# A change to a kernel

A Trainium2 kernel in Tile for eight cores. Each change is traced through the code before it is run; then its result is given, and at the end why.

## The reference

~~~python
import math
import jax, jax.numpy as jnp
from jax import lax
import numpy as np
D_MODEL = 1024
BATCH = 1
SEQ = 1024
DEPTH = 1
HEAD_DIM = 64
N_ATTN_HEADS = 8
ATTN_WIDTH = N_ATTN_HEADS * HEAD_DIM
LRU_WIDTH = D_MODEL - ATTN_WIDTH
N_LRU_BLOCKS = 8
LRU_BLOCK = LRU_WIDTH // N_LRU_BLOCKS
MIX_WIDTH = ATTN_WIDTH + LRU_WIDTH
IN_WIDTH = 3 * ATTN_WIDTH + 2 * LRU_WIDTH
CONV_WIDTH = 4
LRU_C = 8.0
D_FF = 4 * D_MODEL
BLOCK_Q = 128
EPS = 1e-6
kernel_name = 'hymba_style_rglru_stickbreaking_block'
def rms_norm(x, g):
    xf = x.astype(jnp.float32)
    y = xf * lax.rsqrt(jnp.mean(xf * xf, axis=-1, keepdims=True) + EPS)
    return (y * g.astype(jnp.float32)).astype(x.dtype)
def causal_depthwise_conv(u, w, b):
    S = u.shape[1]
    up = jnp.pad(u, ((0, 0), (CONV_WIDTH - 1, 0), (0, 0)))
    out = b
    for k in range(CONV_WIDTH):
        out = out + up[:, k:k + S] * w[k]
    return out
def _linear_rec_combine(left, right):
    a1, b1 = left
    a2, b2 = right
    return a1 * a2, a2 * b1 + b2
def rg_lru(u, w_rg, b_rg, w_ig, b_ig, lam):
    B, S, _ = u.shape
    ub = u.reshape(B, S, N_LRU_BLOCKS, LRU_BLOCK)
    r = jax.nn.sigmoid(jnp.einsum('bsnc,ncd->bsnd', ub, w_rg) + b_rg.reshape(N_LRU_BLOCKS, LRU_BLOCK))
    i = jax.nn.sigmoid(jnp.einsum('bsnc,ncd->bsnd', ub, w_ig) + b_ig.reshape(N_LRU_BLOCKS, LRU_BLOCK))
    r = r.reshape(B, S, LRU_WIDTH).astype(jnp.float32)
    i = i.reshape(B, S, LRU_WIDTH).astype(jnp.float32)
    log_a = -LRU_C * r * jax.nn.softplus(-lam.astype(jnp.float32))
    a = jnp.exp(log_a)
    mult = jnp.sqrt(-jnp.expm1(2.0 * log_a))
    bterm = mult * (i * u.astype(jnp.float32))
    _, h = lax.associative_scan(_linear_rec_combine, (a, bterm), axis=1)
    return h.astype(u.dtype)
def stick_breaking_attention(q, k, v):
    S = q.shape[1]
    scale = 1.0 / math.sqrt(HEAD_DIM)
    qf = q.astype(jnp.float32)
    kf = k.astype(jnp.float32)
    vf = v.astype(jnp.float32)
    outs = []
    for blk in range(S // BLOCK_Q):
        q0 = blk * BLOCK_Q
        end = q0 + BLOCK_Q
        z = jnp.einsum('bqhd,bkhd->bhqk', qf[:, q0:end], kf[:, :end]) * scale
        qpos = q0 + jnp.arange(BLOCK_Q)[:, None]
        kpos = jnp.arange(end)[None, :]
        mask = kpos < qpos
        log_one_minus = jnp.where(mask, jax.nn.log_sigmoid(-z), 0.0)
        suffix = lax.cumsum(log_one_minus, axis=3, reverse=True) - log_one_minus
        log_w = jax.nn.log_sigmoid(z) + suffix
        w = jnp.where(mask, jnp.exp(log_w), 0.0)
        outs.append(jnp.einsum('bhqk,bkhd->bqhd', w, vf[:, :end]))
    return jnp.concatenate(outs, axis=1).astype(v.dtype)
def hybrid_mixer(h, w_in, conv_w, conv_b, w_rg, b_rg, w_ig, b_ig, lam, q_norm_g, k_norm_g, w_out):
    B, S, _ = h.shape
    proj = h @ w_in
    q, k, v, xl, gl = jnp.split(proj, [ATTN_WIDTH, 2 * ATTN_WIDTH, 3 * ATTN_WIDTH, 3 * ATTN_WIDTH + LRU_WIDTH], axis=-1)
    q = rms_norm(q.reshape(B, S, N_ATTN_HEADS, HEAD_DIM), q_norm_g)
    k = rms_norm(k.reshape(B, S, N_ATTN_HEADS, HEAD_DIM), k_norm_g)
    v = v.reshape(B, S, N_ATTN_HEADS, HEAD_DIM)
    attn = stick_breaking_attention(q, k, v).reshape(B, S, ATTN_WIDTH)
    xl = causal_depthwise_conv(xl, conv_w, conv_b)
    lru = rg_lru(xl, w_rg, b_rg, w_ig, b_ig, lam) * jax.nn.gelu(gl)
    return jnp.concatenate([attn, lru], axis=-1) @ w_out
def sq_relu_mlp(h, w_up, w_down):
    return jnp.square(jax.nn.relu(h @ w_up)) @ w_down
def setup_float32(seed: int = 0) -> dict:
    key = jax.random.key(0)
    ks = jax.random.split(key, 17)
    f32 = jnp.float32
    nrm = lambda kk, shape, s: jax.random.normal(kk, shape, f32) * s
    a0 = jax.random.uniform(ks[10], (DEPTH, LRU_WIDTH), f32, minval=0.9, maxval=0.999)
    return {
        'x': jax.random.normal(ks[0], (BATCH, SEQ, D_MODEL), f32),
        'norm1_g': 1.0 + nrm(ks[1], (DEPTH, D_MODEL), 0.02),
        'w_in': nrm(ks[2], (DEPTH, D_MODEL, IN_WIDTH), D_MODEL ** -0.5),
        'conv_w': nrm(ks[3], (DEPTH, CONV_WIDTH, LRU_WIDTH), CONV_WIDTH ** -0.5),
        'conv_b': nrm(ks[4], (DEPTH, LRU_WIDTH), 0.01),
        'w_rg': nrm(ks[5], (DEPTH, N_LRU_BLOCKS, LRU_BLOCK, LRU_BLOCK), LRU_BLOCK ** -0.5),
        'b_rg': nrm(ks[6], (DEPTH, LRU_WIDTH), 0.01),
        'w_ig': nrm(ks[7], (DEPTH, N_LRU_BLOCKS, LRU_BLOCK, LRU_BLOCK), LRU_BLOCK ** -0.5),
        'b_ig': nrm(ks[8], (DEPTH, LRU_WIDTH), 0.01),
        'lru_lambda': jnp.log(a0) - jnp.log1p(-a0),
        'q_norm_g': 1.0 + nrm(ks[11], (DEPTH, HEAD_DIM), 0.02),
        'k_norm_g': 1.0 + nrm(ks[12], (DEPTH, HEAD_DIM), 0.02),
        'w_out': nrm(ks[13], (DEPTH, MIX_WIDTH, D_MODEL), MIX_WIDTH ** -0.5),
        'norm2_g': 1.0 + nrm(ks[14], (DEPTH, D_MODEL), 0.02),
        'w_up': nrm(ks[15], (DEPTH, D_MODEL, D_FF), D_MODEL ** -0.5),
        'w_down': nrm(ks[16], (DEPTH, D_FF, D_MODEL), D_FF ** -0.5),
    }
def reference_float32(x, norm1_g, w_in, conv_w, conv_b, w_rg, b_rg, w_ig, b_ig, lru_lambda, q_norm_g, k_norm_g, w_out, norm2_g, w_up, w_down):
    for l in range(DEPTH):
        h = rms_norm(x, norm1_g[l])
        x = x + hybrid_mixer(h, w_in[l], conv_w[l], conv_b[l], w_rg[l], b_rg[l], w_ig[l], b_ig[l],
                             lru_lambda[l], q_norm_g[l], k_norm_g[l], w_out[l])
        h = rms_norm(x, norm2_g[l])
        x = x + sq_relu_mlp(h, w_up[l], w_down[l])
    return x
_drawn_inputs = setup_float32
def setup_float32(seed=0):
    import zlib
    import numpy as np
    out = dict(_drawn_inputs(seed))
    spreads = {}
    factors = {'norm1_g': 4.154,
     'conv_b': 5.414,
     'b_rg': 33.672,
     'b_ig': 31.594,
     'q_norm_g': 8.0,
     'k_norm_g': 8.0,
     'norm2_g': 9.248}
    for name, (base, spread) in spreads.items():
        noise = np.random.default_rng([zlib.crc32(name.encode()), seed]).standard_normal(out[name].shape)
        drawn = base * np.exp(spread * noise) if base else spread * noise
        out[name] = __import__('jax').numpy.asarray(drawn.astype(out[name].dtype))
    for name, factor in factors.items():
        out[name] = (out[name] * factor).astype(out[name].dtype)
    return out
def setup_inputs():
    return {k: jnp.asarray(v).astype(jnp.bfloat16) for k, v in setup_float32(0).items()}
def reference(**inputs):
    out = reference_float32(**{k: v.astype(jnp.float32) for k, v in inputs.items()})
    return jax.tree.map(lambda v: v.astype(jnp.bfloat16), out)
~~~

## The kernel

This version passes the check below.

~~~python
from contextlib import ExitStack
import concourse.bass as bass
import concourse.tile as tile
from concourse import replica_groups as rg
from concourse import mybir
F32 = mybir.dt.float32
BF16 = mybir.dt.bfloat16
ALU = mybir.AluOpType
ACT = mybir.ActivationFunctionType
AX = mybir.AxisListType
_N_CORES = 8
EPS = 1e-6
ALL = ("core_a", "core_b", "hbm")
def input_shard_spec():
    return {
        "conv_w": (None, None, ALL),
        "conv_b": (None, ALL),
        "b_rg": (None, ALL),
        "b_ig": (None, ALL),
        "lru_lambda": (None, ALL),
        "w_rg": (None, ALL, None, None),
        "w_ig": (None, ALL, None, None),
        "w_out": (None, None, "hbm"),
        "w_up": (None, None, "hbm"),
        "w_down": (None, "hbm", None),
    }
def rev(ap):
    a = [list(d) for d in ap.ap]
    step, num = a[-1]
    a[-1] = [-step, num]
    return bass.AP(tensor=ap.tensor, offset=ap.offset + step * (num - 1), ap=a)
def kernel(tc, ins, outs):
    nc = tc.nc
    out = outs[0][0]
    x = ins["x"][0]
    w_in = ins["w_in"][0]
    w_out = ins["w_out"][0]
    w_up = ins["w_up"][0]
    w_down = ins["w_down"][0]
    V, S, G, T, Y = nc.vector, nc.scalar, nc.gpsimd, nc.tensor, nc.sync
    with ExitStack() as es:
        cst = es.enter_context(tc.sbuf_pool(name="cst", bufs=1))
        l1 = es.enter_context(tc.sbuf_pool(name="l1", bufs=1))
        wk = es.enter_context(tc.sbuf_pool(name="wk", bufs=2))
        sm = es.enter_context(tc.sbuf_pool(name="sm", bufs=2))
        ps = es.enter_context(tc.psum_pool(name="ps", bufs=2))
        pid_y = Y.partition_id()
        es.enter_context(tc.manual_schedule())
        S.preload_act_table_set("sigmoid_and_others")
        hT = [[cst.tile([128, 8, 64, 4], BF16, name=f"hT{c}{b}") for b in range(2)] for c in range(2)]
        mixr = [cst.tile([128, 8, 128], BF16, name=f"mixr{c}") for c in range(2)]
        wz = l1.tile([128, 512], BF16, tag="fin", name="wz")
        V.memset(wz[:], 0.0)
        ident = cst.tile([128, 128], BF16, name="ident")
        mask = cst.tile([128, 128], BF16, name="mask")
        G.memset(ident[:], 1.0)
        G.memset(mask[:], 0.0)
        G.affine_select(out=ident[:], in_=ident[:], pattern=[[-1, 128]], compare_op=ALU.is_equal, fill=0.0, base=0, channel_multiplier=1)
        G.affine_select(out=mask[:], in_=mask[:], pattern=[[-1, 128]], compare_op=ALU.is_gt, fill=-1e30, base=0, channel_multiplier=1)
        mhalf = cst.tile([128, 4], F32, name="mhalf")
        V.memset(mhalf[:], -0.5)
        Ib = []
        for b in range(2):
            t = cst.tile([128, 1025], F32, name=f"I{b}")
            V.memset(t[:, 1024:1025], 1.0)
            Ib.append(t)
        X = [cst.tile([128, 259], BF16, name=f"X{c}") for c in range(2)]
        V.memset(X[0][64:128, 0:3], 0.0)
        wrg = cst.tile([128, 128], BF16, name="wrg")
        wig = cst.tile([128, 128], BF16, name="wig")
        V.memset(wrg[:], 0.0)
        V.memset(wig[:], 0.0)
        xown = l1.tile([128, 1024], BF16, tag="x2b", name="xown")
        for c in range(2):
            Y.dma_start(out=xown[c * 64:(c + 1) * 64, :], in_=x[bass.ds(pid_y * 64 + c * 512, 64), :])
        prow1 = cst.tile([8, 128], BF16, name="prow1")
        Y.dma_start(out=prow1[:], in_=ins["norm1_g"][0].rearrange("(r c) -> r c", c=128))
        win = cst.tile([128, 8, 5, 64], BF16, name="win")
        w_in_v = w_in.rearrange("(k p) c -> p k c", p=128)
        for j in (3, 4, 0, 1, 2):
            Y.dma_start(out=win[:, :, j, :], in_=w_in_v[:, :, bass.ds(pid_y * 64 + j * 512, 64)])
        def dup(ap):
            r = ap.shape[0]
            return ap.unsqueeze(1).to_broadcast([r, 2, 64])
        prow = cst.tile([18, 128], BF16, name="prow")
        def prd(a, b):
            return prow[a:b, :].rearrange("r (h c) -> r h c", h=2)
        for r, nm in ((12, "conv_b"), (13, "b_rg"), (14, "b_ig"), (15, "lru_lambda"), (16, "q_norm_g"), (17, "k_norm_g")):
            G.dma_start(out=prd(r, r + 1), in_=dup(ins[nm][:, :]))
        Y.dma_start(out=prd(8, 12), in_=dup(ins["conv_w"][0]))
        own = (pid_y % 2) * 512
        half = [own, 512 - own]
        for e in range(2):
            Y.dma_start(out=prow[4 * e:4 * e + 4, :], in_=ins["norm2_g"][0, bass.ds(half[e], 512)].rearrange("(r c) -> r c", c=128))
        for t, nm in ((wrg, "w_rg"), (wig, "w_ig")):
            for h in range(2):
                Y.dma_start(out=t[h * 64:(h + 1) * 64, h * 64:(h + 1) * 64], in_=ins[nm][0, 0])
        res = [[t[:].rearrange("p r t k -> p r (t k)") for t in hc] for hc in hT]
        x2s = [[cst.tile([128, 256], BF16, name=f"x2s{c}{q}") for q in range(2)] for c in range(2)]
        dns = [cst.tile([128, 512], BF16, name=f"dns{c}") for c in range(2)]
        shared = [t[:] for t in hT[0] + hT[1] + mixr + x2s[0] + x2s[1] + dns]
        cc = es.enter_context(tc.collective(replica_groups=[list(range(8))], shared_outs=shared, sems=16))
        sems = list(cc.sems)
        def warm(n, nm, tag="z"):
            t = ps.tile([128, 512], F32, tag=tag, name=nm)
            for _ in range(n):
                T.matmul(t[:], lhsT=wz[:, 0:128], rhs=wz[:], start=True, stop=True)
        warm(8, "warm0")
        ss = cst.tile([128, 4], F32, name="ss")
        jk = [sm.tile([128, 512], BF16, tag="sq", name=f"jk{b}") for b in range(2)]
        S.activation(jk[0][:], xown[:, 0:512], ACT.Square, accum_out=ss[:, 0:1])
        V.scalar_tensor_tensor(out=jk[1][:], in0=xown[:, 512:1024], scalar=1.0, in1=xown[:, 512:1024], op0=ALU.mult, op1=ALU.mult, accum_out=ss[:, 1:2])
        V.tensor_tensor(out=ss[:, 2:3], in0=ss[:, 0:1], in1=ss[:, 1:2], op=ALU.add)
        V.tensor_scalar(out=ss[:, 2:3], in0=ss[:, 2:3], scalar1=1.0 / 1024, scalar2=EPS, op0=ALU.mult, op1=ALU.add)
        G.tensor_tensor(out=ss[:, 3:4], in0=ss[:, 2:3], in1=mhalf[:, 0:1], op=ALU.pow)
        dg = cst.tile([128, 128], BF16, name="dg")
        V.tensor_scalar(out=dg[:], in0=ident[:], scalar1=ss[:, 3:4], scalar2=None, op0=ALU.mult)
        hown = l1.tile([128, 2, 2, 64, 4], BF16, tag="h2", name="hown")
        hps = [ps.tile([128, 4, 2, 64], F32, tag="mm", bufs=3, name=f"hps{b}") for b in range(2)]
        for k in range(8):
            T.matmul(hps[k // 4][:, k % 4].rearrange("p c t -> p (c t)"), lhsT=xown[:, k * 128:(k + 1) * 128], rhs=dg[:], start=True, stop=True)
        pp1_ps = ps.tile([128, 8], BF16, tag="ms", bufs=1, name="pp1_ps")
        T.transpose(pp1_ps[:], prow1[:], ident[0:8, 0:8])
        warm(4, "warm1")
        pp_ps = ps.tile([128, 18], BF16, tag="ms", bufs=1, name="pp_ps")
        T.transpose(pp_ps[:], prow[:], ident[0:18, 0:18])
        warm(4, "warm2")
        for c in range(2):
            for b in range(2):
                if c == 0:
                    V.tensor_copy(out=hown[:, c, b, :, 0:2], in_=hps[b][:, 0:2, c, :].rearrange("p k t -> p t k"))
                    S.copy(hown[:, c, b, :, 2:4], hps[b][:, 2:4, c, :].rearrange("p k t -> p t k"))
                elif b == 0:
                    V.tensor_copy(out=hown[:, c, b], in_=hps[b][:, :, c, :].rearrange("p k t -> p t k"))
                else:
                    S.copy(hown[:, c, b], hps[b][:, :, c, :].rearrange("p k t -> p t k"))
                inc = cc.remote_dma_broadcast_einops(hT[c][b][:].rearrange("p r t k -> p r (t k)"), hown[:, c, b].rearrange("p t k -> p (t k)"), remote_sem=sems[[0, 12, 1, 13][2 * c + b]], repeat="R p f -> S p R f")
                cc.wait_inc(sems[[0, 12, 1, 13][2 * c + b]], inc, acquire=[hT[c][b][:]])
        scr2 = cst.tile([128, 4], F32, name="scr2")
        scr3 = cst.tile([1, 4], BF16, name="scr3")
        scr = cst.tile([1, 8], BF16, name="scr")
        xo = [cst.tile([128, 512], BF16, name=f"xo{c}") for c in range(2)]
        wo = cst.tile([128, 8, 512], BF16, name="wo")
        wu = cst.tile([128, 8, 2048], BF16, name="wu")
        wd = cst.tile([128, 16, 1024], BF16, name="wd")
        def load_wu(n, *es):
            for e in es or range(2):
                Y.dma_start(out=wu[:, 4 * e:4 * e + 4, n * 512:(n + 1) * 512], in_=w_up[bass.ds(half[e], 512), n * 512:(n + 1) * 512].rearrange("(k p) f -> p k f", p=128))
        def load_wd(e, q):
            Y.dma_start(out=wd[:, 8 * q:8 * q + 8, e * 512:(e + 1) * 512], in_=w_down[q * 1024:(q + 1) * 1024, bass.ds(half[e], 512)].rearrange("(m p) d -> p m d", p=128))
        def late_weights():
            Y.dma_start(out=scr2[64:65, 0:1], in_=carry[64:65, 1:2])
            load_wu(2, 1)
        def last_weights():
            Y.dma_start(out=scr3[:], in_=live["h2", 0][0:1, 0, 0:4])
            load_wu(3)
            for e in (1, 0):
                for q in range(2):
                    load_wd(e, q)
        pp1 = cst.tile([128, 8], F32, name="pp1")
        V.tensor_copy(out=pp1[:], in_=pp1_ps[:])
        for k in range(8):
            V.tensor_scalar(out=win[:, k], in0=win[:, k], scalar1=pp1[:, k:k + 1], scalar2=None, op0=ALU.mult)
        pp = cst.tile([128, 18], F32, name="pp")
        V.tensor_copy(out=pp[:], in_=pp_ps[:])
        gqk = cst.tile([128, 1], F32, name="gqk")
        bh = cst.tile([128, 2], F32, name="bh")
        dcv = cst.tile([128, 4, 128], BF16, name="dcv")
        sp2 = cst.tile([128, 1], F32, name="sp2")
        def params():
            V.tensor_tensor(out=gqk[:], in0=pp[:, 16:17], in1=pp[:, 17:18], op=ALU.mult)
            V.tensor_scalar(out=bh[:], in0=pp[:, 13:15], scalar1=0.5, scalar2=None, op0=ALU.mult)
            for k in range(4):
                V.tensor_scalar(out=dcv[:, k, :], in0=ident[:], scalar1=pp[:, 8 + k:9 + k], scalar2=None, op0=ALU.mult)
            S.activation(sp2[:], pp[:, 15:16], ACT.Softplus, scale=-1.0)
            S.preload_act_table_set("sigmoid_and_others")
            V.tensor_scalar(out=sp2[:], in0=sp2[:], scalar1=2.0, scalar2=None, op0=ALU.mult)
        vt = cst.tile([128, 8, 64], BF16, name="vt")
        qT = cst.tile([64, 1024], BF16, name="qT")
        kT = cst.tile([64, 1024], BF16, name="kT")
        mix = [cst.tile([128, 4, 2, 128], BF16, name=f"mix{c}") for c in range(2)]
        gls = [cst.tile([128, 256], BF16, name=f"gl{c}") for c in range(2)]
        carry = cst.tile([128, 4], F32, name="carry")
        live = {}
        def xg_mm(c, k0=0, k1=8):
            if k0 == 0:
                live["xg", c] = ps.tile([128, 512], F32, tag="mm", bufs=3, name=f"xg{c}")
            xg = live["xg", c]
            for k in range(k0, k1):
                T.matmul(xg[:], lhsT=win[:, k, 3:5, :].rearrange("p j c -> p (j c)"), rhs=hT[c][k // 4][:].rearrange("p r t k -> p (r t) k")[:, :, k % 4], start=(k == 0), stop=(k == 7))
        def xg_ev(c):
            Xc, xg = X[c], live["xg", c]
            if c == 1:
                S.copy(Xc[0:64, 0:259], xg[0:64, 253:512])
            else:
                V.tensor_copy(out=Xc[0:64, 0:259], in_=xg[0:64, 253:512])
                V.tensor_copy(out=X[1][64:128, 0:3], in_=xg[0:64, 509:512])
        def xg_ev2(c):
            S.copy(X[c][64:128, 3:259], live["xg", c][0:64, 0:256])
        def gl_ev(c):
            xg = live["xg", c]
            S.copy(gls[c][0:64, :], xg[64:128, 256:512])
            S.copy(gls[c][64:128, :], xg[64:128, 0:256])
        def qkv_mm(c, h, *tiles):
            i = 4 * c + 2 * h
            if ("pj", c, h) not in live:
                live["pj", c, h] = ps.tile([128, 2, 256], F32, tag="mm", bufs=3, name=f"pj{i}")
            pj = live["pj", c, h]
            for a in tiles or range(2):
                for k in range(8):
                    T.matmul(pj[:, a, 0:192], lhsT=hT[c][k // 4][:].rearrange("p r t k -> p (r t) k")[:, 128 * (2 * h + a):128 * (2 * h + a + 1), k % 4], rhs=win[:, k, 0:3, :].rearrange("p j c -> p (j c)"), start=(k == 0), stop=(k == 7))
        def qkv_sq(c, h):
            i = 4 * c + 2 * h
            pj = live["pj", c, h]
            sq = sm.tile([128, 2, 128], F32, tag="sq", name=f"sq{i}")
            S.activation(sq[:], pj[:, :, 0:128], ACT.Square)
            live["sq", c, h] = sq
        def qkv_v(c, h):
            i = 4 * c + 2 * h
            S.copy(vt[:, i:i + 2, :], live["pj", c, h][:, :, 128:192])
        def qkv_st(c, h):
            i = 4 * c + 2 * h
            st = sm.tile([128, 2, 4], F32, tag="st", name=f"st{i}")
            V.tensor_reduce(out=st[:, 0, :], in_=live["sq", c, h][:].rearrange("p a (j b) -> p (a j) b", j=2), axis=AX.X, op=ALU.add)
            V.tensor_scalar(out=st[:, 0, :], in0=st[:, 0, :], scalar1=64.0 * EPS, scalar2=None, op0=ALU.add)
            live["st", c, h] = st
        def qkv_pow(c, h):
            st = live["st", c, h]
            G.tensor_tensor(out=st[:, 1, :], in0=st[:, 0, :], in1=mhalf[:], op=ALU.pow)
        def qk_n(c, h):
            i = 4 * c + 2 * h
            pj, st = live["pj", c, h], live["st", c, h]
            qk = sm.tile([128, 2, 2, 64], BF16, tag="qk", name=f"qk{i}")
            V.tensor_tensor(out=qk[:], in0=pj[:, :, 0:128].rearrange("p a (j b) -> p a j b", j=2), in1=st[:, 1, :].rearrange("p (a j) -> p a j", a=2).unsqueeze(3).to_broadcast([128, 2, 2, 64]), op=ALU.mult)
            live["qk", c, h] = qk
        def qk_t(c, h):
            i = 4 * c + 2 * h
            qk = live["qk", c, h]
            qkT = ps.tile([128, 2, 128], BF16, tag="ms", bufs=1, name=f"qkT{i}")
            live["qkT", c, h] = qkT
            for a in range(2):
                T.transpose(qkT[:, a, :], qk[:, a].rearrange("p j b -> p (j b)"), ident[:])
            V.tensor_scalar(out=qT[:, i * 128:(i + 2) * 128], in0=qkT[0:64].rearrange("p a t -> p (a t)"), scalar1=gqk[0:64, :], scalar2=None, op0=ALU.mult)
        def k_ev(c, h):
            i = 4 * c + 2 * h
            qkT = live["qkT", c, h]
            S.copy(kT[:, i * 128:(i + 2) * 128], qkT[64:128].rearrange("p a t -> p (a t)"))
        def Z(i):
            n = (i + 1) * 128
            s = wk.tile([128, 1024], F32, tag="s", name=f"s{i}")
            for k0 in range(0, n, 512):
                m = min(512, n - k0)
                z = ps.tile([128, 512], F32, tag="z", name=f"z{i}_{k0}")
                last = k0 + m == n
                T.matmul(z[:, 0:m], lhsT=qT[:, i * 128:(i + 1) * 128], rhs=kT[:, k0:k0 + m], start=True, stop=not last)
                if last:
                    T.matmul(z[:, m - 128:m], lhsT=ident[:], rhs=mask[:], start=False, stop=True)
                live["z", i, k0] = z
            live["s", i] = s
        def SG(i):
            n = (i + 1) * 128
            for k0 in range(0, n, 512):
                m = min(512, n - k0)
                S.activation(live["s", i][:, k0:k0 + m], live["z", i, k0][:, 0:m], ACT.Sigmoid, scale=-8.0)
        def SC(i, eng=G):
            SCN(i)
            SUB(i, eng)
        def SCN(i):
            n = (i + 1) * 128
            o = 1024 - n
            I = Ib[i % 2]
            sr = rev(live["s", i][:, 0:n])
            V.tensor_tensor_scan(out=rev(I[:, o:1024]), data0=sr, data1=sr, initial=1.0, op0=ALU.mult, op1=ALU.min)
        def SUB(i, eng=G):
            n = (i + 1) * 128
            o = 1024 - n
            I = Ib[i % 2]
            w = wk.tile([128, 1024], BF16, tag="w", name=f"w{i}")
            eng.tensor_tensor(out=w[:, 0:n], in0=I[:, o + 1:1025], in1=I[:, o:1024], op=ALU.subtract)
            live["w", i] = w
        def W(i):
            w = live["w", i]
            tp = ps.tile([128, 8, 128], BF16, tag="tp", name=f"wtp{i}")
            for k in range(i + 1):
                T.transpose(tp[:, k, :], w[:, k * 128:(k + 1) * 128], ident[:])
            live["wtp", i] = tp
        def WE(i, eng=None):
            tp = live["wtp", i]
            wT = wk.tile([128, 8, 128], BF16, tag="wT", name=f"wT{i}")
            if eng is V:
                V.tensor_copy(out=wT[:, 0:i + 1], in_=tp[:, 0:i + 1])
            else:
                S.copy(wT[:, 0:i + 1], tp[:, 0:i + 1])
            live["wT", i] = wT
        def PV(i):
            wT, j = live["wT", i], i % 2
            if j == 0:
                live["po", i // 2] = ps.tile([64, 2, 128], F32, tag="ms", bufs=1, name=f"po{i}")
            po = live["po", i // 2]
            for k in range(i + 1):
                T.matmul(po[:, j, :], lhsT=vt[:, k, :], rhs=wT[:, k, :], start=(k == 0), stop=(k == i))
        def MX(g):
            S.copy(mix[g // 2][0:64, 2 * (g % 2):2 * (g % 2) + 2, :, :], live["po", g][:].unsqueeze(2).to_broadcast([64, 2, 2, 128]))
        def lt(nm, c, dt=F32):
            t = l1.tile([128, 256], dt, tag=nm, name=f"{nm}{c}")
            live[nm, c] = t
            return t
        def lru_u(c):
            gl, Xc = gls[c][:], X[c]
            u_ps = ps.tile([128, 256], F32, tag="z", name=f"u_ps{c}")
            for k in range(4):
                T.matmul(u_ps[:], lhsT=dcv[:, k, :], rhs=Xc[:, k:k + 256], start=(k == 0), stop=(k == 3))
            u = lt("u", c, BF16)
            S.activation(u[:], u_ps[:], ACT.Identity, bias=pp[:, 12:13])
        def lru_g2(c):
            gl = gls[c][:]
            g2 = lt("g2", c)
            S.activation(g2[:], gl, ACT.Square, scale=0.044715 ** 0.5)
        def lru_g2v(c):
            gl, g2 = gls[c][:], live["g2", c]
            V.scalar_tensor_tensor(out=g2[:], in0=g2[:], scalar=1.0, in1=gl, op0=ALU.add, op1=ALU.mult)
        def lru_g(c):
            u = live["u", c]
            ri = ps.tile([128, 2, 256], F32, tag="z", name=f"ri{c}")
            T.matmul(ri[:, 0, :], lhsT=wrg[:], rhs=u[:], start=True, stop=True)
            T.matmul(ri[:, 1, :], lhsT=wig[:], rhs=u[:], start=True, stop=True)
            live["ri", c] = ri
        def lru_r(c):
            ri = live["ri", c]
            S.activation(lt("tr", c)[:], ri[:, 0, :], ACT.Tanh, bias=bh[:, 0:1], scale=0.5)
            S.activation(lt("ti", c)[:], ri[:, 1, :], ACT.Tanh, bias=bh[:, 1:2], scale=0.5)
        def lru_t(c):
            S.activation(lt("th", c)[:], live["tr", c][:], ACT.Tanh, bias=sp2[:], scale=sp2[:])
        def lru_tg(c):
            tg = lt("tg", c)
            S.activation(tg[:], live["g2", c][:], ACT.Tanh, scale=(2.0 / 3.141592653589793) ** 0.5)
        def lru_v(c):
            b, u = lt("b", c), live["u", c]
            if c == 0:
                G.tensor_tensor(out=b[:], in0=live["ti", c][:], in1=u[:], op=ALU.mult)
                G.tensor_tensor(out=b[:], in0=b[:], in1=u[:], op=ALU.add)
            else:
                V.scalar_tensor_tensor(out=b[:], in0=live["ti", c][:], scalar=1.0, in1=u[:], op0=ALU.add, op1=ALU.mult)
        def lru_d(c):
            d, r = lt("d", c), lt("rc", c)
            V.tensor_scalar(out=d[:], in0=live["th", c][:], scalar1=1.0, scalar2=None, op0=ALU.add)
            V.reciprocal(out=r[:], in_=d[:])
        def lru_br(c):
            b = live["b", c]
            G.tensor_tensor(out=b[:], in0=b[:], in1=live["rc", c][:], op=ALU.mult)
        def lru_a(c):
            G.tensor_scalar(out=lt("a", c)[:], in0=live["rc", c][:], scalar1=2.0, scalar2=-1.0, op0=ALU.mult, op1=ALU.add)
        def lru_vg(c):
            tg = live["tg", c]
            V.scalar_tensor_tensor(out=tg[:], in0=tg[:], scalar=1.0, in1=gls[c][:], op0=ALU.add, op1=ALU.mult)
        def lru_e(c):
            S.preload_act_table_set("sqrt_and_others")
            S.activation(lt("sqt", c)[:], live["th", c][:], ACT.Sqrt)
        def tanh_set():
            S.preload_act_table_set("sigmoid_and_others")
        def lru_h(c):
            a, b, sq, tg = live["a", c], live["b", c], live["sqt", c], live["tg", c]
            V.scalar_tensor_tensor(out=b[:], in0=b[:], scalar=0.5, in1=sq[:], op0=ALU.mult, op1=ALU.mult)
            h = lt("h", c)
            init = 0.0 if c == 0 else carry[64:128, 1:2]
            V.tensor_tensor_scan(out=h[64:128, :], data0=a[64:128, :], data1=b[64:128, :], initial=init, op0=ALU.mult, op1=ALU.add)
            V.tensor_copy(out=carry[0:64, 0:1], in_=h[64:128, 255:256])
            for q in range(2):
                sl = slice(64 * (1 - q), 64 * (1 - q) + 64)
                if q == 1:
                    V.tensor_tensor_scan(out=h[sl, :], data0=a[sl, :], data1=b[sl, :], initial=carry[0:64, 0:1], op0=ALU.mult, op1=ALU.add)
                    if c == 0:
                        V.tensor_copy(out=carry[64:128, 1:2], in_=h[0:64, 255:256])
                for e in range(2):
                    (G if q == 0 else V).tensor_tensor(out=mix[c][64:128, 2 * q:2 * q + 2, e, :], in0=h[sl, :].rearrange("p (a b) -> p a b", a=2), in1=tg[sl, :].rearrange("p (a b) -> p a b", a=2), op=ALU.mult)
        def send(peer, sem, dst, src, acquire):
            for arm in tc.SwitchCoreId(engines=(mybir.EngineType.Pool,), n=128):
                r = arm.logical % 8
                phys = [rg.logical_to_physical_core_id(arm.logical - r + q) for q in range(8)]
                mask = lambda q: rg.get_dma_mask_from_physical(phys[q], phys[peer(q)])
                pa = rg.PhysicalAddress.from_phys(phys[peer(r)])
                cc.remote_dma(dst(r), src, remote_sem=sem, pid=pa.pnc, routing_id=pa.rid, dma_engine_mask=mask(r))
                n = sum(bin(mask(q)).count("1") for q in range(8) if peer(q) == r)
                if n:
                    cc.wait_inc(sem, n, acquire=[acquire])
        def sibling(r):
            return r ^ 1
        def a2a(c):
            inc = cc.remote_dma_broadcast_einops(mixr[c][:], mix[c][:].rearrange("p a b t -> p (a b t)"), remote_sem=sems[2 + c], rearrange="R p (S t) -> S p R t")
            cc.wait_inc(sems[2 + c], inc, acquire=[mixr[c][:]])
        def y_mm(c, q):
            y = live["y", c, q] = ps.tile([128, 256], F32, tag="mm", bufs=3, name=f"y{c}{q}")
            cols = slice(256 * q, 256 * q + 256)
            if c == 0:
                T.matmul(y[:], lhsT=ident[:], rhs=xo[c][:, cols], start=True, stop=False)
            for k in range(8):
                T.matmul(y[:], lhsT=mixr[c][:, k, :], rhs=wo[:, k, cols], start=(c == 1 and k == 0), stop=(k == 7))
            if q == 0:
                live["x2", c] = wk.tile([128, 512], F32, tag="x2", name=f"x2{c}")
                live["x2b", c] = l1.tile([128, 512], BF16, tag="x2b", name=f"x2b{c}")
                live["h2", c] = l1.tile([128, 8, 128], BF16, tag="h2", name=f"h2{c}")
                live["s2", c] = sm.tile([128, 4], F32, tag="s2", name=f"s2{c}")
        def y_out(c, q, dst):
            cols = slice(256 * q, 256 * q + 256)
            if c == 0:
                S.copy(dst[:, cols], live["y", c, q][:])
            else:
                V.tensor_tensor(out=dst[:, cols], in0=live["y", c, q][:], in1=xo[c][:, cols], op=ALU.add)
        def y_b(c, q):
            y_out(c, q, live["x2b", c])
        def y_send(c, q):
            send(sibling, sems[4 + c + 10 * q], lambda r: x2s[c][q][:], live["x2b", c][:, 256 * q:256 * q + 256], x2s[c][q][:])
        def y_x(c):
            for q in range(2):
                y_out(c, q, live["x2", c])
        def y_sq(c):
            jk = sm.tile([128, 512], BF16, tag="sq", name=f"jk{c}")
            s2 = live["s2", c]
            S.activation(jk[:], live["x2", c][:], ACT.Square, accum_out=s2[:, 0:1])
            for q in range(2):
                S.activation(jk[:, 0:256], x2s[c][q][:], ACT.Square, accum_out=s2[:, 1 + q:2 + q])
        def y_t(c, e, q=0):
            if e:
                tp = live["htp", c, e, q] = ps.tile([128, 2, 128], BF16, tag="tp", name=f"htp{c}{e}{q}")
                for k in range(2):
                    T.transpose(tp[:, k, :], x2s[c][q][:, k * 128:(k + 1) * 128], ident[:])
            else:
                tp = live["htp", c, e, q] = ps.tile([128, 4, 128], BF16, tag="tp", name=f"htp{c}{e}")
                for k in range(4):
                    T.transpose(tp[:, k, :], live["x2b", c][:, k * 128:(k + 1) * 128], ident[:])
        def y_h(c, e, q=0):
            k0, n = 4 * e + 2 * q, 4 - 2 * e
            V.tensor_tensor(out=live["h2", c][:, k0:k0 + n, :], in0=live["htp", c, e, q][:], in1=pp[:, k0:k0 + n].unsqueeze(2).to_broadcast([128, n, 128]), op=ALU.mult)
        def up_mm(c, n, *es):
            h2 = live["h2", c]
            if ("actT", c) not in live:
                live["actT", c] = l1.tile([128, 16, 128], BF16, tag="actT", name=f"actT{c}")
            if ("up", c, n) not in live:
                live["up", c, n] = ps.tile([128, 4, 128], F32, tag="mm", bufs=3, name=f"up{c}{n}")
            up = live["up", c, n]
            for e, j in {(): [(None, j) for j in range(4)], (0,): [(0, 0)], (1,): [(1, 0), (None, 1), (None, 2), (None, 3)], (2,): [(1, 0), (None, 1)], (3,): [(None, 2), (None, 3)]}[es]:
                m = 4 * n + j
                for k in range(8) if e is None else range(4 * e, 4 * e + 4):
                    T.matmul(up[:, j, :], lhsT=wu[:, k, m * 128:(m + 1) * 128], rhs=h2[:, k, :], start=(k == 0), stop=(k == 7))
        def up_ev(c, n):
            ru = wk.tile([128, 4, 128], BF16, tag="ru", name=f"ru{c}{n}")
            S.activation(ru[:], live["up", c, n][:], ACT.Relu)
            live["ru", c, n] = ru
        def up_a(c, n):
            ru = live["ru", c, n]
            V.tensor_tensor(out=live["actT", c][:, 4 * n:4 * n + 4, :], in0=ru[:], in1=ru[:], op=ALU.mult)
        def r2_v(c):
            s2 = live["s2", c]
            r2 = sm.tile([128, 2], F32, tag="r2", name=f"r2{c}")
            V.tensor_reduce(out=r2[:, 0:1], in_=s2[:, 0:3], axis=AX.X, op=ALU.add)
            V.tensor_scalar(out=r2[:, 0:1], in0=r2[:, 0:1], scalar1=1.0 / 1024, scalar2=EPS, op0=ALU.mult, op1=ALU.add)
            V.reciprocal(out=r2[:, 1:2], in_=r2[:, 0:1])
            live["r2", c] = r2
        def dn_mm(c, e, c0=0, c1=512, m0=0, m1=16):
            if (c, e, c0) not in live:
                live[c, e, c0] = ps.tile([128, c1 - c0], F32, tag="mm", bufs=3, name=f"dn{c}{e}{c0}")
            for m in range(m0, m1):
                T.matmul(live[c, e, c0][:], lhsT=live["actT", c][:, m, :], rhs=wd[:, m, e * 512 + c0:e * 512 + c1], start=(m == 0), stop=(m == 15))
        def dn_sib(c):
            po = wk.tile([128, 512], BF16, tag="po", name=f"po{c}")
            V.tensor_scalar(out=po[:], in0=live[c, 1, 0][:], scalar1=live["r2", c][:, 1:2], scalar2=None, op0=ALU.mult)
            live["po_s", c] = po
        def dn_sib_send(c):
            send(sibling, sems[6 + c], lambda r: dns[c][:], live["po_s", c][:], dns[c][:])
        def dn_pre(c):
            x2 = live["x2", c]
            V.tensor_tensor(out=x2[:], in0=x2[:], in1=dns[c][:], op=ALU.add)
        def dn_own(c, c0=0, c1=512):
            fo = wk.tile([128, c1 - c0], BF16, tag="fo", name=f"fo{c}{c0}")
            V.scalar_tensor_tensor(out=fo[:], in0=live[c, 0, c0][:], scalar=live["r2", c][:, 1:2], in1=live["x2", c][:, c0:c1], op0=ALU.mult, op1=ALU.add)
            if c1 - c0 == 512:
                for b in range(2):
                    send(lambda r: 0, sems[8 + b], lambda r: res[c][b][:, r], fo[:, 256 * b:256 * b + 256], res[c][b])
            else:
                b, o = c0 // 256, c0 % 256
                part = res[c][b][:, :, o:o + c1 - c0]
                send(lambda r: 0, sems[4 if o else 10 + b], lambda r: part[:, r], fo[:], part)
        def store(c, c0, c1):
            b, o = c0 // 256, c0 % 256
            part = res[c][b][:, :, o:o + c1 - c0].rearrange("p (a b) f -> p a b f", b=2)
            for q in range(2):
                (S if q else Y).dma_start(out=out[c * 512:(c + 1) * 512, q * 512 + c0:q * 512 + c1].rearrange("(a p) f -> p a f", p=128), in_=part[:, :, q])
        xg_mm(0)
        qkv_mm(0, 0)
        params()
        xg_ev(0)
        Y.dma_start(out=scr[0:1, 0:1], in_=X[0][0:1, 8:9])
        for c in range(2):
            Y.dma_start(out=xo[c][:], in_=x[bass.ds((pid_y // 2) * 128 + c * 512, 128), bass.ds(own, 512)])
        for h in range(2):
            Y.dma_start(out=wo[h * 64:(h + 1) * 64], in_=w_out[h * 512:(h + 1) * 512, :].rearrange("(k p) d -> p k d", p=64))
        for n in range(2):
            load_wu(n)
        load_wu(2, 0)
        xg_ev2(0)
        gl_ev(0)
        qkv_mm(0, 1)
        qkv_sq(0, 0)
        qkv_st(0, 0)
        qkv_pow(0, 0)
        qkv_v(0, 0)
        lru_g2(0)
        lru_g2v(0)
        qkv_sq(0, 1)
        lru_u(0)
        lru_tg(0)
        qkv_st(0, 1)
        qk_n(0, 0)
        qkv_pow(0, 1)
        lru_vg(0)
        xg_mm(1, 0, 2)
        lru_g(0)
        qk_t(0, 0)
        lru_r(0)
        k_ev(0, 0)
        lru_v(0)
        lru_t(0)
        xg_mm(1, 2, 4)
        qk_n(0, 1)
        Z(0)
        qk_t(0, 1)
        Z(1)
        SG(0)
        k_ev(0, 1)
        SG(1)
        SC(0)
        lru_d(0)
        lru_br(0)
        SC(1)
        lru_a(0)
        xg_mm(1, 4, 6)
        Z(2)
        Z(3)
        SG(2)
        SG(3)
        lru_e(0)
        xg_mm(1, 6, 8)
        qkv_v(0, 1)
        SC(2)
        W(0)
        W(1)
        WE(0, V)
        WE(1, V)
        qkv_mm(1, 0)
        SCN(3)
        SUB(3, V)
        W(2)
        PV(0)
        PV(1)
        WE(2)
        W(3)
        xg_ev(1)
        xg_ev2(1)
        WE(3)
        MX(0)
        lru_h(0)
        qkv_mm(1, 1, 0)
        PV(2)
        PV(3)
        MX(1)
        a2a(0)
        lru_u(1)
        qkv_mm(1, 1, 1)
        late_weights()
        qkv_sq(1, 0)
        gl_ev(1)
        qkv_st(1, 0)
        qkv_pow(1, 0)
        lru_g(1)
        qkv_sq(1, 1)
        qkv_v(1, 0)
        qkv_v(1, 1)
        qkv_st(1, 1)
        qkv_pow(1, 1)
        warm(2, "warm3", "tp")
        qk_n(1, 0)
        qk_n(1, 1)
        y_mm(0, 0)
        y_b(0, 0)
        y_send(0, 0)
        y_mm(0, 1)
        y_b(0, 1)
        y_send(0, 1)
        tanh_set()
        qk_t(1, 0)
        k_ev(1, 0)
        y_t(0, 0)
        y_h(0, 0)
        last_weights()
        lru_r(1)
        y_x(0)
        qk_t(1, 1)
        k_ev(1, 1)
        Z(4)
        SG(4)
        up_mm(0, 0, 0)
        up_mm(0, 1, 0)
        warm(2, "warm4", "tp")
        y_t(0, 1, 0)
        y_h(0, 1, 0)
        y_t(0, 1, 1)
        y_h(0, 1, 1)
        SC(4)
        up_mm(0, 0, 2)
        Z(5)
        SG(5)
        up_mm(0, 0, 3)
        up_mm(0, 1, 1)
        lru_t(1)
        lru_g2(1)
        SC(5)
        up_ev(0, 0)
        y_sq(0)
        Z(6)
        SG(6)
        W(4)
        WE(4, V)
        lru_g2v(1)
        lru_tg(1)
        r2_v(0)
        up_a(0, 0)
        lru_v(1)
        lru_d(1)
        lru_br(1)
        lru_a(1)
        up_mm(0, 2)
        up_ev(0, 1)
        SC(6)
        Z(7)
        SG(7)
        up_a(0, 1)
        W(5)
        WE(5, V)
        PV(4)
        up_ev(0, 2)
        lru_e(1)
        up_mm(0, 3)
        SC(7)
        W(6)
        WE(6, V)
        PV(5)
        MX(2)
        up_a(0, 2)
        lru_vg(1)
        dn_mm(0, 1, m1=8)
        up_ev(0, 3)
        up_a(0, 3)
        W(7)
        WE(7)
        PV(6)
        lru_h(1)
        dn_mm(0, 1, m0=8, m1=12)
        PV(7)
        MX(3)
        a2a(1)
        dn_mm(0, 1, m0=12)
        dn_sib(0)
        dn_mm(0, 0, m1=3)
        y_mm(1, 0)
        y_b(1, 0)
        y_send(1, 0)
        y_mm(1, 1)
        y_b(1, 1)
        y_send(1, 1)
        dn_sib_send(0)
        y_x(1)
        dn_mm(0, 0, m0=3, m1=8)
        y_t(1, 0)
        y_h(1, 0)
        dn_pre(0)
        dn_mm(0, 0, m0=8)
        y_t(1, 1, 0)
        y_h(1, 1, 0)
        y_t(1, 1, 1)
        y_h(1, 1, 1)
        dn_own(0)
        up_mm(1, 0, 0)
        up_mm(1, 1, 0)
        up_mm(1, 0, 1)
        up_ev(1, 0)
        up_a(1, 0)
        y_sq(1)
        store(0, 0, 256)
        store(0, 256, 512)
        up_mm(1, 1, 1)
        up_ev(1, 1)
        up_a(1, 1)
        r2_v(1)
        up_mm(1, 2)
        up_ev(1, 2)
        up_a(1, 2)
        up_mm(1, 3)
        up_ev(1, 3)
        up_a(1, 3)
        dn_mm(1, 1)
        dn_sib(1)
        dn_sib_send(1)
        dn_mm(1, 0, 0, 256)
        dn_mm(1, 0, 256, 512)
        dn_pre(1)
        dn_own(1, 0, 256)
        dn_own(1, 256, 512)
        store(1, 0, 256)
        store(1, 256, 512)
~~~

## The check

Each version is built for the chip and then run in the instruction-level simulator with its race detector on. The run must end, and the outputs must be finite and agree with the reference within bounds. A version can fail by a data race, a semaphore race, a deadlock, NaN or inf, wrong values, a read of memory that it has not written, or a refusal by the build. The simulator fills memory that was never written with NaN and refuses most reads of bytes that still belong to an earlier tile. Tile gives a tile its slot at its first write; tiles of one tag take their slots in the order in which the code first writes them, while other ready work may be reordered; a deadlock over slots is found when the kernel is built.

## Change 1, to the kernel above

~~~diff
--- before.py
+++ after.py
@@ -57,6 +57,8 @@
         G.memset(mask[:], 0.0)
         G.affine_select(out=ident[:], in_=ident[:], pattern=[[-1, 128]], compare_op=ALU.is_equal, fill=0.0, base=0, channel_multiplier=1)
         G.affine_select(out=mask[:], in_=mask[:], pattern=[[-1, 128]], compare_op=ALU.is_gt, fill=-1e30, base=0, channel_multiplier=1)
+        lnb = cst.tile([128, 1], F32, name="lnb")
+        V.memset(lnb[:], 1e-18)
         mhalf = cst.tile([128, 4], F32, name="mhalf")
         V.memset(mhalf[:], -0.5)
         Ib = []
@@ -167,6 +169,7 @@
         bh = cst.tile([128, 2], F32, name="bh")
         dcv = cst.tile([128, 4, 128], BF16, name="dcv")
         sp2 = cst.tile([128, 1], F32, name="sp2")
+        nsp4 = cst.tile([128, 1], F32, name="nsp4")
         def params():
             V.tensor_tensor(out=gqk[:], in0=pp[:, 16:17], in1=pp[:, 17:18], op=ALU.mult)
             V.tensor_scalar(out=bh[:], in0=pp[:, 13:15], scalar1=0.5, scalar2=None, op0=ALU.mult)
@@ -175,6 +178,7 @@
             S.activation(sp2[:], pp[:, 15:16], ACT.Softplus, scale=-1.0)
             S.preload_act_table_set("sigmoid_and_others")
             V.tensor_scalar(out=sp2[:], in0=sp2[:], scalar1=2.0, scalar2=None, op0=ALU.mult)
+            V.tensor_scalar(out=nsp4[:], in0=sp2[:], scalar1=-2.0, scalar2=None, op0=ALU.mult)
         vt = cst.tile([128, 8, 64], BF16, name="vt")
         qT = cst.tile([64, 1024], BF16, name="qT")
         kT = cst.tile([64, 1024], BF16, name="kT")
@@ -341,21 +345,18 @@
                 G.tensor_tensor(out=b[:], in0=b[:], in1=u[:], op=ALU.add)
             else:
                 V.scalar_tensor_tensor(out=b[:], in0=live["ti", c][:], scalar=1.0, in1=u[:], op0=ALU.add, op1=ALU.mult)
-        def lru_d(c):
-            d, r = lt("d", c), lt("rc", c)
-            V.tensor_scalar(out=d[:], in0=live["th", c][:], scalar1=1.0, scalar2=None, op0=ALU.add)
-            V.reciprocal(out=r[:], in_=d[:])
-        def lru_br(c):
+        def lru_ab(c):
             b = live["b", c]
-            G.tensor_tensor(out=b[:], in0=b[:], in1=live["rc", c][:], op=ALU.mult)
-        def lru_a(c):
-            G.tensor_scalar(out=lt("a", c)[:], in0=live["rc", c][:], scalar1=2.0, scalar2=-1.0, op0=ALU.mult, op1=ALU.add)
+            V.scalar_tensor_tensor(out=b[:], in0=live["a", c][:], scalar=1.0, in1=b[:], op0=ALU.add, op1=ALU.mult)
         def lru_vg(c):
             tg = live["tg", c]
             V.scalar_tensor_tensor(out=tg[:], in0=tg[:], scalar=1.0, in1=gls[c][:], op0=ALU.add, op1=ALU.mult)
         def lru_e(c):
-            S.preload_act_table_set("sqrt_and_others")
-            S.activation(lt("sqt", c)[:], live["th", c][:], ACT.Sqrt)
+            l1t = lt("l1t", c)
+            S.preload_act_table_set("natural_log_exp_and_others")
+            S.activation(l1t[:], live["th", c][:], ACT.Ln, bias=lnb[:])
+            S.activation(lt("a", c)[:], live["tr", c][:], ACT.Exp, scale=nsp4[:], bias=nsp4[:])
+            S.activation(lt("sqt", c)[:], l1t[:], ACT.Exp, scale=0.5)
         def tanh_set():
             S.preload_act_table_set("sigmoid_and_others")
         def lru_h(c):
@@ -529,10 +530,7 @@
         k_ev(0, 1)
         SG(1)
         SC(0)
-        lru_d(0)
-        lru_br(0)
         SC(1)
-        lru_a(0)
         xg_mm(1, 4, 6)
         Z(2)
         Z(3)
@@ -549,6 +547,7 @@
         qkv_mm(1, 0)
         SCN(3)
         SUB(3, V)
+        lru_ab(0)
         W(2)
         PV(0)
         PV(1)
@@ -625,9 +624,6 @@
         r2_v(0)
         up_a(0, 0)
         lru_v(1)
-        lru_d(1)
-        lru_br(1)
-        lru_a(1)
         up_mm(0, 2)
         up_ev(0, 1)
         SC(6)
@@ -647,6 +643,7 @@
         MX(2)
         up_a(0, 2)
         lru_vg(1)
+        lru_ab(1)
         dn_mm(0, 1, m1=8)
         up_ev(0, 3)
         up_a(0, 3)
~~~

### Trace

1. The hunks, in order.
   - Hunk 1 adds `lnb`, a [128,1] F32 tile in `cst`, set by `V.memset(lnb[:], 1e-18)`.
   - Hunk 2 adds `nsp4`, [128,1] F32 in `cst`.
   - Hunk 3 writes `nsp4` in `params()` as `sp2 * -2.0`, after `sp2` has been doubled.
   - Hunk 4 removes `lru_d`, `lru_br` and `lru_a` (tags `d` and `rc`, and the Pool writer of `a`). It adds `lru_ab` on Vector, which rewrites `b` from `a`. `lru_e` now makes `l1t` (new tag), `a` and `sqt` with Ln, Exp, Exp under another table set.
   - Hunks 5 to 8 drop the calls of the removed functions and place `lru_ab(0)` after `SUB(3, V)` and `lru_ab(1)` after `lru_vg(1)`.
   - No PSUM bank, semaphore or matmul changes, and `lru_h` is not in the diff.

2. New constants. Is `lnb` written before it is read? The memset stands in the prologue, and the first read is `bias=lnb[:]` in `lru_e(0)`, much later. `nsp4` is written in `params()`, which is called right after `qkv_mm(0, 0)` and before `lru_e(0)`. The value read there is the doubled `sp2`, since the `scalar1=2.0` line comes just above on the same tile. With sp = softplus(-lam), `sp2` = 2·sp and `nsp4` = -4·sp. Both reads follow their writes under the same names, and Tile derives the waits.

3. Order and names around `lru_e(0)`. It reads `live["th", 0]`, made by `lru_t(0)`, and `live["tr", 0]`, made by `lru_r(0)`; both calls come before it. It sets `live["a", 0]`, `live["l1t", 0]` and `live["sqt", 0]`. Next, `lru_ab(0)` reads `live["a", 0]` and `live["b", 0]`; `b` came from `lru_v(0)` on Pool. Finally `lru_h(0)` reads `a`, `b`, `sqt` and `tg`, all present. For c = 1 the sequence is `lru_r(1)`, `lru_t(1)`, `lru_v(1)`, `lru_e(1)`, `lru_vg(1)`, `lru_ab(1)`, `lru_h(1)`. No name is missing.

4. Slots. `l1` has one buffer per tag. Does the longer life of `tr` or the later write of `a` collide? `tr1` is first written in `lru_r(1)`, after `lru_e(0)`, the last reader of `tr0`, in program order. `a1` is first written in `lru_e(1)`, after `lru_h(0)` has read `a0`. `l1t1` is first written after `l1t0` was read by the Exp inside `lru_e(0)`. Every release precedes, in the printed order, the write that needs it, so no cycle over slots arises.

5. Space. `l1t` takes 256 × 4 = 1024 bytes per partition. Tags `d` and `rc` took 1024 each and are gone, so `l1` loses 1024 bytes. The two [128,1] constants are 4 bytes each before padding. Total use falls.

6. Operand rules. `S.activation(lt("a", c)[:], live["tr", c][:], ACT.Exp, scale=nsp4[:], bias=nsp4[:])` has the form of the passing `lru_t` line with `sp2`, and the Trainium skill's ScalarE page gives bias and scale as immediates or per-partition pointer operands. `lru_ab` has two SBUF inputs over all 128 partitions, both starting in quadrant 0, so the rule against different start quadrants is met. Its output coincides exactly with `in1`.

7. Table set. The skill's ScalarE page names `natural_log_exp_and_others` as holding both exp and ln, so one load covers all three activations. Does a later Tanh or Sigmoid run under it? After `lru_e(0)` come Copy, Identity and Square, then `tanh_set()`, and only then `lru_r(1)`, `SG(4)` to `SG(7)`, `lru_t(1)` and `lru_tg(1)`. After `lru_e(1)` only Copy, Relu and Square follow. In the c = 0 stretch `SG(2)` and `SG(3)` precede `lru_e(0)`, and `lru_tg(0)` does as well. This holds.

8. NaN from Ln? `th` is tanh(`sp2`·`tr` + `sp2`) with `tr` at or above -1 and `sp2` positive, so `th` is not negative. Where the gate saturates to `tr` = -1, `th` = 0 and Ln sees 1e-18, giving about -41.4. Exp of half of that is about 1e-9, near the former Sqrt(0) = 0. Values stay finite.

9. Is `a` right? r = 0.5·(1 + `tr`), so log_a = -8·r·sp = -4·sp·(1 + `tr`). The new Exp computes exp(`nsp4`·`tr` + `nsp4`) = exp(-4·sp·(1 + `tr`)), which is a. The former line gave 2/(1+th) - 1 = (1-th)/(1+th) with th = tanh(-log_a/2), the same a. The recurrence factor agrees.

10. Is the input term the same size? The former `lru_br` multiplied `b` = (ti+1)·u by `rc` = 1/(1+th). From step 9, 1 + a = 2/(1+th), so `rc` = (1+a)/2. The new `lru_ab` line has `scalar=1.0, in1=b[:], op0=ALU.add, op1=ALU.mult`, giving `b` = (a+1)·(ti+1)·u. This is twice the former value. Is the half taken elsewhere?

11. The candidates for that half:
    - `sqt` = exp(0.5·ln(th)) = sqrt(th), equal to the former Sqrt.
    - `lru_vg` is unchanged: (tg+1)·gl, which is 2·gelu.
    - `lru_v` is unchanged.
    - `lru_h` still has `scalar=0.5, in1=sq[:], op0=ALU.mult, op1=ALU.mult`.

    Does that 0.5 already have a use? The reference term is mult·i·u, where mult = sqrt(1-a²) = 2·sqrt(th)/(1+th) and i = (ti+1)/2. Their product is sqrt(th)·rc·(ti+1)·u, with no half left. The 0.5 in `lru_h` therefore cancels the factor 2 in `tg` and is already spent.

12. A number: th = 0.05 gives rc = 0.95238 and a = 0.90476. Formerly `b` became 0.5·0.2236·0.95238·(ti+1)·u = 0.1065·(ti+1)·u. Now it is 0.5·0.2236·1.90476·(ti+1)·u = 0.2130·(ti+1)·u. At th = 0.9, a = 0.05263 and 1 + a = 1.05263 against rc = 0.52632, again a factor of 2 exactly.

13. Carry to the output. The scan is linear in `b` with initial 0.0, and for c = 1 `carry` comes from the already doubled scan. So `h` doubles at every position in both chunks. Partitions 64 to 127 of `mix[0]` and `mix[1]`, the LRU half of the mixer input, are doubled; `a2a` spreads this to all cores, and `y_mm` adds the surplus to `x2`. Then norm2, the squared ReLU (norm2_g scaled by 9.248) and the down projection run on a changed direction. The RMS division cannot undo it, because x and the attention half are not doubled. This is far above rounding.

14. Removed blocks. The dropped Pool ops carried only the waits for `b`, `rc` and `a`; Vector's `lru_ab` now depends on Pool's `b` for c = 0 and on ScalarE's `a`, both visible to Tile. Nothing else waited on them.

15. Weighing. The build, slots, table sets and ordering close on the printed lines. The remaining fault is numerical and certain on every schedule: `(a+1)` replaces `1/(1+th)` without the factor 1/2, while `lru_h` keeps 0.5. The run is expected to end with finite outputs that disagree with the reference.

Verdict before the run: it gives wrong values (chance of passing: 4 in 100).

### Result

The version gave wrong values.

~~~text
AssertionError: relative error 2.705716e-01 > 2e-2
assert 0.27057164040637527 < 0.02
~~~

## Trying a fix

Steps 10 and 11 already found the fault: lru_ab makes b twice what lru_br made, and the 0.5 in lru_h is already spent on the factor 2 in tg. The message's relative error 2.705716e-01 against the bound 2e-2 fits that doubled LRU half. A repair has to supply one more half, for both chunks; lru_h serves both.

~~~diff
--- before.py
+++ after.py
@@ -362,5 +362,5 @@
         def lru_h(c):
             a, b, sq, tg = live["a", c], live["b", c], live["sqt", c], live["tg", c]
-            V.scalar_tensor_tensor(out=b[:], in0=b[:], scalar=0.5, in1=sq[:], op0=ALU.mult, op1=ALU.mult)
+            V.scalar_tensor_tensor(out=b[:], in0=b[:], scalar=0.25, in1=sq[:], op0=ALU.mult, op1=ALU.mult)
             h = lt("h", c)
             init = 0.0 if c == 0 else carry[64:128, 1:2]
~~~

With scalar=0.25 the input term is 0.25·(1+a)·(ti+1)·u·sqrt(th), which equals the former 0.5·rc·(ti+1)·u·sqrt(th) for both chunks. The patch changes one immediate, so slots, waits and space stay as in the failing version, which ran to its comparison. What could remain is a smaller error from Ln and Exp in place of Sqrt, or from Exp for a; both are far below the bound of 2e-2. Chance of passing: 95 in 100.

The patched version passed the check.

The pass confirms that the missing half was the only fault the check could see. It does not show `scalar=0.25` on a chip, where the patched version was not run. The patch cures the fault, adds no order and gives up no part of the change.

## Why change 1 failed

The rule comes from the code: the recurrent half is the product of `h` and `tg`, so the factors by which the input term in `b` and the gate in `tg` differ from the reference terms must multiply out to one. Before the change `rc` carried the half that 1+a lacks, and that protected the untouched `scalar=0.5` line. The wrong factor is in the arithmetic itself, so a chip would compute the same wrong values.

The trace in hindsight. The forecast before the first run was right, by the real cause. Steps 10 and 11 decided it and hold: the factor 1+a against (1+a)/2, and the 0.5 in `lru_h` already spent on the doubled gelu. The numbers of step 12 recount correctly.

One statement is false in passing. Step 14 says "Nothing else waited on them", but `lru_h` read the `b` of `lru_br` and the `a` of `lru_a`, so its Vector instructions waited on those Pool results. The finding does not rest on it.

The failing run shows that neither the build nor the simulator's race checks stopped this version before the value comparison. The pass of the patched version, which differs in one immediate, supports the new Ln and Exp forms of `sqt` and `a` for these inputs.

To carry over. When a gate's algebra is rewritten, write the old and new factor in one variable and follow each constant to the last product that uses it; here 1/(1+th) became 1+a, which is twice as large, while the 0.5 in the untouched `lru_h` was already spent on the doubled gelu.
